# A change to a kernel

A Trainium2 kernel in raw Bass. Each change is traced through the code before it is run; then its result is given, and at the end why.

## The inputs

From the reference program:

~~~python
D_MODEL = 1024
BATCH = 1
SEQ = 1024
DEPTH = 1
DEC_BATCH = 8
DEC_SEQ = 8
PAST_LEN = 2048
PAGE_SIZE = 128
HEAD_DIM = 64
N_RWKV_HEADS = 8
RWKV_WIDTH = N_RWKV_HEADS * HEAD_DIM
N_Q_HEADS = 8
N_KV_HEADS = 2
GROUP = N_Q_HEADS // N_KV_HEADS
ATT_WIDTH = N_Q_HEADS * HEAD_DIM
KV_WIDTH = N_KV_HEADS * HEAD_DIM
MIX_WIDTH = RWKV_WIDTH + ATT_WIDTH
DECAY_LORA = 64
AAA_LORA = 64
GATE_LORA = 128
RWKV_COLS = 3 * RWKV_WIDTH + DECAY_LORA + AAA_LORA + GATE_LORA
IN_COLS = RWKV_COLS + ATT_WIDTH + 2 * KV_WIDTH
RWKV_SPLITS = (RWKV_WIDTH, 2 * RWKV_WIDTH, 3 * RWKV_WIDTH,
               3 * RWKV_WIDTH + DECAY_LORA, 3 * RWKV_WIDTH + DECAY_LORA + AAA_LORA)
WINDOW = 128
ROPE_THETA = 500000.0
ROPE_DIM = HEAD_DIM // 4
D_FF = 2816
N_ADA = 9
NORM_EPS = 1e-5
LNX_EPS = 64e-5
NEG_INF = -1e30
kernel_name = 'hymba_rwkv7_swa_sink_macaron_adaln_step'
~~~

The reference program's inputs, by name, type and shape:

~~~text
x_prompt: float32 [1, 1024, 1024]
x_sample: float32 [8, 8, 1024]
c_prompt: float32 [1, 1024]
c_sample: float32 [8, 1024]
state_wkv: float32 [1, 8, 8, 64, 64]
state_shift: float32 [1, 8, 1792]
cache_k: float32 [1, 8, 128, 2, 64]
cache_v: float32 [1, 8, 128, 2, 64]
w_ada: float32 [1, 1024, 9216]
b_ada: float32 [1, 9216]
norm_ffn1: float32 [1, 1024]
ffn1_w_gu: float32 [1, 1024, 5632]
ffn1_w_down: float32 [1, 2816, 1024]
norm_mix: float32 [1, 1024]
w_in: float32 [1, 1024, 2560]
mu_shift: float32 [1, 1792]
rwkv_w0: float32 [1, 512]
rwkv_w2: float32 [1, 64, 512]
rwkv_a0: float32 [1, 512]
rwkv_a2: float32 [1, 64, 512]
rwkv_g2: float32 [1, 128, 512]
rwkv_k_k: float32 [1, 512]
rwkv_k_a: float32 [1, 512]
rwkv_r_k: float32 [1, 8, 64]
ln_x_w: float32 [1, 512]
ln_x_b: float32 [1, 512]
attn_sinks: float32 [1, 8]
w_out: float32 [1, 1024, 1024]
norm_ffn2: float32 [1, 1024]
ffn2_w_gu: float32 [1, 1024, 5632]
ffn2_w_down: float32 [1, 2816, 1024]
norm_final: float32 [1024]
~~~

## The kernel

This version passes the check below. Parts that the changes do not touch are left out, as marked.

~~~python
from contextlib import ExitStack
import numpy as np
import concourse.bass as bass
from concourse import mybir
F32 = mybir.dt.float32
F32R = mybir.dt.float32r
ALU = mybir.AluOpType
ACT = mybir.ActivationFunctionType
AX = mybir.AxisListType
P = 128
D = 1024
KD = D // P
NP_TOK = 1024
NSEQ = 8
TSEQ = 8
NS_TOK = NSEQ * TSEQ
T = NP_TOK + NS_TOK
D_FF = 2816
# ... lines 19 to 27 left out
TILES = [(0, 368), (368, 368), (736, 352)]
TW = 368
NT = len(TILES)
# ... lines 31 to 50 left out
WT_AT = HL_AT + KD * TB
ACT_AT = WT_AT + 64 * KB
TMP_AT = ACT_AT + 4 * TB
END = 229368
SLOT = 1472
# ... lines 56 to 60 left out
def make_constants():
# ... lines 62 to 73 left out
    before, upto = lo[:, None] < lc[None, :], lo[:, None] <= lc[None, :]
# ... lines 75 to 119 left out
class Core:
    def __init__(self, nc, dram, ctx):
        self.nc, self.dram, self.ctx = nc, dram, ctx
        self.phase_sems = []
        self.psum = [ctx.enter_context(nc.psum_tensor(f"bank{i}", [P, 512], F32)) for i in range(8)]
# ... lines 125 to 148 left out
        self.last = self.at("last", KEPT_AT + 1536, [P, 9, UC])
# ... lines 150 to 163 left out
    def sem(self, name):
        sem = self.nc.alloc_semaphore(name)
        self.phase_sems.append(sem)
        return sem
# ... lines 168 to 177 left out
def per_seq(ap):
    return ap.rearrange("p (s t) -> p s t", t=TSEQ)
def over_tokens(ap):
    return ap.unsqueeze(2).broadcast_to([P, NSEQ, TSEQ])
class Ada:
    def __init__(self, k, name, buffers, bank):
        self.k, self.bank = k, k.psum[bank]
# ... lines 185 to 192 left out
    def product(self, pe, q, b, count):
        pe.wait_ge(self.loaded[b], 16 * count)
        for h in range(2):
            for j in range(4):
                ins = pe.matmul(self.bank[32 * j:32 * j + 32, 0:256], self.k.cT[:, 2 * q + h, :],
                                self.buffers[b][:, h, 256 * j:256 * j + 256], start=(q == 0 and h == 0),
                                stop=(q == 3 and h == 1))
        ins.then_inc(self.used, 1)
# ... lines 201 to 225 left out
class Norm:
    def __init__(self, k, name, i_shift, bank, sq_at, t_at, root_at):
        self.k, self.i_shift = k, i_shift
        self.bank = k.psum[bank:bank + NT]
# ... lines 230 to 240 left out
    def squares(self, act, t, j, after=None):
        a, n = TILES[t]
        if t >= 1:
            act.wait_ge(self.sq_used, 2 * t + j - 1)
        if after is not None:
            act.wait_ge(after, 2 * t + j + 1)
        act.activation(self.sq[j][:, :, 0:n], self.k.x[:, 4 * j:4 * j + 4, a:a + n], ACT.Square).then_inc(self.sq_done, 1)
# ... lines 248 to 290 left out
    def scaled(self, dve, t, inverse_next):
        for c in range(KD):
            self.step(dve, t, c)
            if c == 4 and inverse_next:
                self.inverse(dve, t + 1)
        if t == NT - 1:
            self.samples(dve)
    def low(self, dve, t, c, done):
        a, n = self.spans(t)
        dve.wait_ge(self.hi_done, KD * t + c + 1)
        dve.scalar_tensor_tensor(self.k.hl[:, c, a:a + n], self.t[c % 4][:, 0:n], self.k.mod(self.i_shift, c),
                                 self.k.hh[:, c, a:a + n].bitcast(F32), ALU.add, ALU.subtract).then_inc(done, 1)
# ... lines 303 to 364 left out
def three_passes(pe, out, pairs):
    last = len(pairs) - 1
    for n, (wh, wl, rh, rl) in enumerate(pairs):
        pe.matmul(out, wh, rh, start=(n == 0), stop=False)
        pe.matmul(out, wh, rl, start=False, stop=False)
        ins = pe.matmul(out, wl, rh, start=False, stop=(n == last))
    return ins
def add_gated(dve, k, i_gate, c, tile, bank, scratch):
    a, n = TILES[tile]
    np_ = min(n, NP_TOK - a)
    if isinstance(c, int):
        x, gate = k.x[:, c, :], k.mods[:, i_gate * KD + c, :]
    else:
        x = k.x[:, bass.ds(c, 1), :].rearrange("p o n -> p (o n)")
        gate = k.mods[:, bass.ds(c + i_gate * KD, 1), :].rearrange("p o s -> p (o s)")
    ins = dve.scalar_tensor_tensor(x[:, a:a + np_], bank[:, 0:np_], gate[:, 0:1], x[:, a:a + np_], ALU.mult, ALU.add)
    if np_ < n:
        ins = dve.tensor_tensor(per_seq(scratch), per_seq(bank[:, np_:n]), over_tokens(gate[:, 1:9]), ALU.mult)
# ... lines 383 to 385 left out
class Inputs:
# ... lines 387 to 397 left out
        self.x_turned, self.x_low, self.x_high = (k.sem(n) for n in ("x_turned", "x_low", "x_high"))
# ... lines 399 to 470 left out
    def act(self, act):
        k, norm = self.k, self.norm
        def evac(j):
            n = self.tokens(j)
            act.wait_ge(self.x_turned, j + 1)
            act.copy(k.x[:, 0:4, P * j:P * j + n], k.psum[2 * (j % 2)][:, 0:4 * n].rearrange("p (c t) -> p c t", t=n)
                     ).then_inc(self.x_low, 1)
        def squares(t):
            act.wait_ge(self.x_low, 3 * t + 3)
            norm.squares(act, t, 0)
            act.wait_ge(self.x_high, 3 * t + 3)
            norm.squares(act, t, 1)
# ... lines 483 to 496 left out
    def dve(self, dve):
        k, norm, ada = self.k, self.norm, self.ada
        def evac(j):
            n = self.tokens(j)
            dve.wait_ge(self.x_turned, j + 1)
            dve.tensor_copy(k.x[:, 4:8, P * j:P * j + n], k.psum[2 * (j % 2) + 1][:, 0:4 * n].rearrange("p (c t) -> p c t", t=n)
                            ).then_inc(self.x_high, 1)
# ... lines 504 to 523 left out
OUT_WHOLE = 5
OUT_ORDER = [(n, t) for n in range(OUT_WHOLE) for t in range(NT)] + [(n, t) for t in range(NT) for n in range(OUT_WHOLE, KD)]
class OutWeights:
    SPLITS = (43520, 51712, 28 * KB, 59904)
    def __init__(self, k):
        self.w = k.dram["w_out"][0]
        self.first = k.at("w_out_first", X_AT + 18 * TB, [P, KD, P])
# ... lines 531 to 534 left out
        self.hi_done, self.lo_done = k.sem("w_out_hi_done"), k.sem("w_out_lo_done")
# ... lines 536 to 543 left out
SH = 272
S_TILES = [(SH * t, SH) for t in range(4)]
KH = KD // 2
BLK_W = KH * P
BLK_X = KH * SH
# ... lines 549 to 557 stand in the diff
SNAP_AT = XHI_AT + 7 * 4 * BLK_X
TMP0_AT = SNAP_AT + 5 * 4 * SH
ROOT_AT = TMP0_AT + 4 * BLK_W
SLOT0_AT = WT_AT
SLOT1_HI_AT = SLOT0_AT + 2 * 7 * 4 * BLK_W
SCRATCH_AT = SLOT1_HI_AT + 7 * 4 * BLK_W
# ... lines 564 to 571 left out
def after(eng, sem, n):
    if not isinstance(n, int) or n > 0:
        eng.wait_ge(sem, n)
class BlockNorm:
    W = SH // 4
    def __init__(self, k, name, i_shift, t0, mean_at, spread_banks, sq, roots):
# ... lines 578 to 580 left out
        self.sq_done, self.sq_used, self.root_done, self.inv_done, self.spread_mm, self.xhat_done, self.h_done, self.smp_done = (
            k.sem(f"{name}_{n}") for n in ("sq_done", "sq_used", "root_done", "inv_done", "spread_mm", "xhat_done", "h_done",
                                           "smp_done"))
    def mean(self, t):
        bank, col = self.mean_at[t - self.t0]
        return bank[:, col:col + self.W]
    def squares(self, act, t, j):
        a, n = S_TILES[t]
        q = 2 * (t - self.t0) + j
        after(act, self.sq_used, q - len(self.sq) + 1)
        act.activation(self.sq[q % len(self.sq)][:].rearrange("p (c n) -> p c n", c=KH), self.k.x[:, KH * j:KH * j + KH, a:a + n],
                       ACT.Square).then_inc(self.sq_done, 1)
    def means(self, pe, t, j):
        q, w = 2 * (t - self.t0) + j, self.W
        bank, col = self.mean_at[t - self.t0]
# ... lines 596 to 608 left out
    def spread(self, pe, t, bank=None):
        w = self.W
        bank = bank or self.spread_banks[t - self.t0]
# ... lines 612 to 619 left out
    def shifted(self, act, t, c, out, n_before):
        n = min(SH, NP_TOK - S_TILES[t][0])
        act.wait_ge(self.xhat_done, n_before + 1)
        act.activation(out[:, 0:n], out[:, 0:n], ACT.Identity, scale=self.k.mod(self.i_shift + 1, c),
                       bias=self.k.mod(self.i_shift, c)).then_inc(self.h_done, 1)
    def samples(self, dve, j, block):
        mods, n = self.k.mods, NP_TOK - S_TILES[3][0]
        view = block.rearrange("p (c n) -> p c n", c=KH)[:, :, n:SH].rearrange("p c (s t) -> p c s t", t=TSEQ)
        def over(i):
            return mods[:, i * KD + KH * j:i * KD + KH * j + KH, 1:9].unsqueeze(3).broadcast_to([P, KH, NSEQ, TSEQ])
        dve.drain()
# ... lines 631 to 645 stand in the diff
    SETS = [3, 2, 3, 2, 0, 1, 2, 0, 1, 2]
    EARLY = 4
    LAST = 7
    def __init__(self, k):
        self.k = k
        self.weight = k.at("y_weight", B12_AT, [P, D])
        rows = [k.at(f"y_rows{j}", SLOT0_AT + 4096 * (j - self.EARLY), [P, KD, P]) for j in range(self.EARLY, len(self.TOKENS))]
        self.rows = [k.x[:, :, a:a + n] for a, n in self.TOKENS[:self.EARLY]] + [r[:] for r in rows]
        self.sums = k.at("y_sums", SUMS_AT, [P, len(self.TOKENS), 4])
        self.weight_in, self.x_final, self.turned, self.squared, self.root_done, self.inv_done, self.half_done, self.half_scaled, self.act_scaled, self.rows_done, self.y_out = (
            k.sem(f"y_{n}") for n in ("weight_in", "x_final", "turned", "squared", "root_done", "inv_done", "half_done", "half_scaled", "act_scaled", "rows_done", "y_out"))
    def bank(self, j, h):
        return self.k.psum[(0, 2, 6, 4)[self.SETS[j]] + h][0:self.TOKENS[j][1], :].rearrange("p (c n) -> p c n", n=P)
# ... lines 659 to 662 left out
    def weight_of(self, j, h):
        return self.weight[0:self.TOKENS[j][1], D // 2 * h:D // 2 * h + D // 2].rearrange("p (c n) -> p c n", n=P)
    def turn(self, pe, j, chunks):
        a, n = self.TOKENS[j]
# ... lines 667 to 674 stand in the diff
    def pe_tile(self, pe, j):
        if j >= self.EARLY:
            pe.wait_ge(self.x_final, 1)
        self.set_free(pe, j)
        self.turn(pe, j, range(KD)).then_inc(self.turned, 1)
# ... lines 680 to 691 left out
        return act.activation(self.row(j, h), self.bank(j, h), ACT.Square, accum_out=self.col(j, h))
# ... lines 693 to 697 left out
    def squares(self, act, j):
        act.wait_ge(self.turned, j + 1)
        self.square(act, j, 0)
        self.square(act, j, 1)
        self.root(act, j)
# ... lines 703 to 717 left out
    def half_scale(self, act, j, of):
        act.wait_ge(self.inv_done, j + 1)
        act.activation(self.row(j, 0), of, ACT.Copy, scale=self.col(j, 3)).then_inc(self.act_scaled, 1)
# ... lines 721 to 724 left out
    def scaled(self, dve, j):
        self.inverse(dve, j)
        if j == 0:
            dve.wait_ge(self.weight_in, 16)
        dve.scalar_tensor_tensor(self.row(j, 1), self.bank(j, 1), self.col(j, 3), self.weight_of(j, 1),
                                 ALU.mult, ALU.mult).then_inc(self.rows_done, 1)
# ... lines 731 to 733 left out
    def pool(self, pool):
        pool.wait_ge(self.weight_in, 16)
        for j in range(self.LAST):
            row = self.row(j, 0)
            pool.wait_ge(self.act_scaled, j + 1)
# ... lines 739 to 744 left out
    def sync(self, sp):
        k = self.k
        for j, (a, n) in enumerate(self.TOKENS):
            sp.wait_ge(self.rows_done, j + 1)
            if j < len(self.TOKENS) - 1:
                sp.wait_ge(self.half_scaled, j + 1)
            else:
                sp.wait_ge(self.act_scaled, self.LAST + 1)
# ... lines 753 to 759 left out
def ffn(k, name, w_gu, w_down, i_shift):
    nc = k.nc
    first = i_shift == 0
    i_gate = i_shift + 2
    FC = 2
    NGRP = D_FF // P // FC
    NU = FC * NT
    ND = KD * NT
# ... lines 768 to 777 left out
    scratch = k.at(f"{name}_scratch", TMP_AT + 4 * SLOT, [P, 2, NS_TOK])
# ... lines 779 to 783 left out
    act_done, dn_mm, dn_free = (k.sem(f"{name}_{n}") for n in ("act_done", "dn_mm", "dn_free"))
    gu = w_gu[0].rearrange("(k p) (h f n) -> p f k h n", p=P, h=2, n=P)
    dn = w_down[0].rearrange("(g c p) n -> p g c n", p=P, c=FC)
    if first:
# ... lines 788 to 795 left out
        gate, gate_turned, gate_n = ada, inputs.turned, 2
    else:
        gate, gate_turned, gate_n = Ada(k, "gate2", [WT_AT + 43520], 7), k.psum[7][:, 256:512], 0
        wo, out_scratch = k.w_out, k.at("w_out_scratch", WT_AT + 61440, [P, 2, NS_TOK])
        out_mm, out_free, x_whole = k.sem("w_out_mm"), k.sem("w_out_free"), k.sem("x_whole")
        NOUT = len(OUT_ORDER)
        outputs = Outputs(k)
    LATE = range(1, 4) if first else range(1, 1)
    with nc.Block() as block:
# ... lines 805 to 912 left out
        def _(pe):
# ... lines 914 to 921 left out
            def down(g, t, c, banks=4):
# ... lines 923 to 951 left out
            def group(g, modulation=False):
# ... lines 953 to 1106 left out
        def _(dve):
# ... lines 1108 to 1128 left out
            def summed(g, v, banks=4):
                t, c = v // KD, v % KD
                dve.wait_ge(dn_mm, ND * g + v + 1)
                add_gated(dve, k, i_gate, c, t, k.psum[4 + v % banks], scratch[:, v % 2]).then_inc(dn_free, 1)
            def group(g, modulation=False):
# ... lines 1134 to 1180 left out
            def last_group():
# ... lines 1182 to 1199 left out
                dve.wait_ge(dn_lo_done, NGRP)
                win.high(dve, 0)
                finish_mods(dve, k, 4)
                for v in range(ND):
# ... lines 1204 to 1215 left out
                    dve.wait_ge(dn_mm, ND * g + v + 1)
                    dve.scalar_tensor_tensor(k.x[:, c, a:NP_TOK], bank[:, 0:NP_TOK - a], gate_of[:, 0:1], k.x[:, c, a:NP_TOK],
                                             ALU.mult, ALU.add)
                    dve.tensor_tensor(per_seq(last_scratch[:, c]), per_seq(bank[:, NP_TOK - a:n]), over_tokens(gate_of[:, 1:9]),
                                      ALU.mult).then_inc(dn_free, 1)
# ... lines 1221 to 1230 left out
            dve.sem_inc(dn_free, 4)
# ... lines 1232 to 1234 left out
            if first:
# ... lines 1236 to 1240 left out
                dve.wait_ge(gate.used, 4 * gate_n + 2)
# ... lines 1242 to 1254 left out
def block_ffn(k, name, w_gu, w_down, i_shift):
    nc = k.nc
    i_gate = i_shift + 2
    FC = 2
    NGRP = D_FF // P // FC
    ND = 2 * KD
# ... lines 1261 to 1272 left out
    scratch = k.at(f"{name}_scratch", SCRATCH_AT, [P, 2, NS_TOK])
    x_raw = k.at(f"{name}_x_raw", XLO_AT, [P, 7 * BLK_X])
    x_lo = k.at(f"{name}_x_lo", XLO_AT, [P, 7 * BLK_X], F32R)
    x_hi = k.at(f"{name}_x_hi", XHI_AT, [P, 7 * BLK_X], F32R)
# ... lines 1277 to 1281 left out
    norms = [BlockNorm(k, f"{name}_n0", i_shift, 0, [(k.psum[4], 384), (k.psum[5], 384)], [k.psum[4], k.psum[5]], first_sq,
# ... lines 1283 to 1289 left out
    p1_taken, p5_used, p6_used, p7_used, p2_used, p4_used, c12_done = (
        k.sem(f"{name}_{n}") for n in ("p1_taken", "p5_used", "p6_used", "p7_used", "p2_used", "p4_used", "c12_done"))
    silu1_done, silu2_done, gated1, gated2, high1, high2, act1_done, act2_done, inv_taken = (
        k.sem(f"{name}_{n}") for n in ("silu1_done", "silu2_done", "gated1", "gated2", "high1", "high2", "act1_done", "act2_done",
# ... lines 1294 to 1300 stand in the diff
    wo = k.w_out
    out_mm, out_free, x_whole = k.sem("w_out_mm"), k.sem("w_out_free"), k.sem("x_whole")
    outputs = Outputs(k)
    def w_blk(i):
        return slice(BLK_W * i, BLK_W * i + BLK_W)
    def x_blk(i):
        return slice(BLK_X * i, BLK_X * i + BLK_X)
    def of_unit(g, j):
        return FC * g + j
    def b_blocks(q):
        if q == 0:
            return raw_h[0][:, 0:BLK_X], raw_h[1][:, 0:BLK_X], raw_h[0][:, BLK_X:], raw_h[1][:, BLK_X:]
        return x_raw[:, x_blk(X_B11)], b12[:], x_raw[:, x_blk(X_B21)], x_raw[:, x_blk(X_B22)]
    def chunk_of(q, t, c):
        b11, b12_, b21, b22 = b_blocks(q)
        block = (b11 if c < KH else b21) if t % 2 == 0 else (b12_ if c < KH else b22)
        return block[:, SH * (c % KH):SH * (c % KH) + SH]
# ... lines 1318 to 1331 stand in the diff
            def up_block(out, f, h, half, loaded):
                ks = slice(KH * half, KH * half + KH)
                src = gu[:, f, ks, h] if isinstance(f, int) else gu[:, bass.ds(f, 1), ks, h].rearrange("p o k n -> p (o k) n")
                sp.dma_start(out.rearrange("p (k n) -> p k n", n=P), src).then_inc(loaded, 16)
# ... lines 1336 to 1354 left out
            def next_group(G, g):
                next_up(G, 0, g)
                next_up(G, 1, g)
                sp.wait_ge(dn_mm, ND * G + ND)
                load_dn(g)
            first_up(0)
            gate.load(sp, 8, 0, 0)
            for n in range(2, KD):
                sp.wait_ge(wo.lo_done, n - 1)
                wo.load(sp, n, n % 2, wo.raw[n % 2])
                if 3 <= n <= 5:
                    sp.wait_ge(gate.used, n - 2)
                    gate.load(sp, 8, n - 2, 0)
            sp.wait_ge(k.wkv_out, 16 * (2 * PAIRS + 1))
            sp.wait_ge(out_mm, NT * OUT_WHOLE + 2 * 3 + 1)
            first_up(1)
            for i in (X_B11, X_B22, X_B21):
                wait_x_low(sp, 0, i)
            sp.wait_ge(sum_t4, 1)
            sp.wait_ge(sum_t3, 1)
            load_dn(0)
# ... lines 1376 to 1387 stand in the diff
            def out_low(n):
                pool.wait_ge(wo.hi_done, n + 1)
                pool.tensor_tensor(wo.lo[n % 4], wo.raw[n % 2][:], wo.hi[n % 4].bitcast(F32), ALU.subtract).then_inc(wo.lo_done, 1)
            def pieces(at):
                return [slice(a, a + BLK_W) for a in range(at.start, at.stop, BLK_W)]
            def sum_s3(G, j, tmp=None):
                a21 = up_tmp[j] if tmp is None else tmp
                pool.wait_ge(a1_in[j], 32 * G + 32)
                after(pool, prod_done[W_S3], of_unit(G, j) - 1)
                pool.tensor_tensor(up_raw[j][:, w_blk(W_S3)], up_raw[j][:, w_blk(W_A11)], a21[:], ALU.subtract).then_inc(s3_done, 1)
# ... lines 1398 to 1415 left out
            def group(G):
                up_lows(G, 1)
                sum_s3(G + 1, 0)
                dn_low(G)
                sum_s1(G + 1, 0)
                sum_s3(G + 1, 1)
                up_lows(G + 1, 0)
                sum_s1(G + 1, 1)
            def minus(out, x, y):
# ... lines 1425 to 1440 stand in the diff
                pool.wait_ge(norm.h_done, 2 * KH)
                pool.wait_ge(norm.smp_done, 1)
                pool.wait_ge(prod_done[X_T1], n)
                minus(x_raw[:, x_blk(X_T1)], b12_, b11).then_inc(sum_t1, 1)
                pool.wait_ge(norm.h_done, 3 * KH)
                pool.wait_ge(norm.smp_done, 2)
                pool.wait_ge(prod_done[X_T3], n)
                minus(x_raw[:, x_blk(X_T3)], b22, b12_).then_inc(sum_t3, 1)
                pool.drain()
                minus(x_raw[:, x_blk(X_T2)], b22, x_raw[:, x_blk(X_T1)]).then_inc(sum_t2, 1)
                up_low(NGRP, 0, 0)
                pool.drain()
                pool.wait_ge(norm.h_done, 4 * KH)
                pool.wait_ge(prod_done[X_T4], n)
                minus(x_raw[:, x_blk(X_T4)], b21, x_raw[:, x_blk(X_T2)]).then_inc(sum_t4, 1)
                up_low(NGRP, 0, 1)
            for n in range(1, KD):
                out_low(n)
            sum_s3(0, 0, first_tmp[0])
            sum_s1(0, 0, first_tmp[0])
# ... lines 1461 to 1467 stand in the diff
            up_lows(G, 1)
            sum_s3(G + 1, 0)
            dn_low(G)
# ... lines 1471 to 1480 left out
        def _(pe):
            def product(G, j, i, x_new=None):
# ... lines 1483 to 1502 left out
                for c in range(KH):
                    w, x = slice(BLK_W * i + P * c, BLK_W * i + P * c + P), slice(BLK_X * i + SH * c, BLK_X * i + SH * c + SH)
                    pe.matmul(out, up_hi[j][:, w], x_hi[:, x], start=(c == 0), stop=False)
# ... lines 1506 to 1526 stand in the diff
                for j in range(FC):
                    for i in range(7):
                        product(G, j, i, x_new if j == 0 else None)
                for v in range(ND):
                    down(G, v)
            def output_projection():
                norm = norms[0]
                for v, (n, t) in enumerate(OUT_ORDER):
                    a, w = TILES[t]
                    pe.wait_ge(wo.lo_done, n + 1)
                    if v >= 4:
                        pe.wait_ge(out_free, v - 3)
                    three_passes(pe, k.psum[v % 4][:, 0:w],
                                 [(wo.hi[n % 4][:, c], wo.lo[n % 4][:, c], k.hh[:, c, a:a + w], k.hl[:, c, a:a + w])
                                  for c in range(KD)]).then_inc(out_mm, 1)
                    if v in (4, 6, 8, 10):
                        gate.product(pe, v // 2 - 2, 0, v // 2 - 1)
                    if v == 14:
                        gate.turn(pe, 0, gate_turned)
                    if v in (18, 21):
                        norm.means(pe, v // 3 - 6, 0)
                        norm.means(pe, v // 3 - 6, 1)
                    if v in (19, 22):
                        norm.spread(pe, v // 3 - 6)
# ... lines 1551 to 1557 stand in the diff
            pe.wait_ge(out_free, len(OUT_ORDER))
            for j in range(FC):
                for i in range(7):
                    product(0, j, i, 0 if j == 0 else None)
            early_means()
            with pe.Fori(1, NGRP - 1) as g:
                group(g)
            G = NGRP - 1
            for j in range(FC):
                for i in range(7):
                    product(G, j, i)
                    if j == 0 and i == 5:
                        pe.wait_ge(norms[1].inv_done, 2)
                        norms[1].spread(pe, 2, k.psum[7])
                    if j == 1 and i == 0:
# ... lines 1573 to 1595 stand in the diff
                    outputs.pe_first_half(pe, v - KD + 2)
            outputs.pe_end(pe)
        @block.scalar
        def _(act):
            def take_p1(G, j):
                f = of_unit(G, j)
                act.wait_ge(prod_done[0], f + 1)
                after(act, p2_used, f - 1)
                act.copy(p1s[j][:], prod[0]).then_inc(p1_taken, 1)
            def swish2(G, j):
                act.wait_ge(c12_done, of_unit(G, j) + 1)
                act.activation(prod[3], prod[3], ACT.Silu).then_inc(silu2_done, 1)
            def swish1(G, j):
                act.wait_ge(p2_used, of_unit(G, j) + 1)
                act.wait_ge(act2_done, of_unit(G, j) + 1)
                act.activation(prod[3], p1s[j][:], ACT.Silu).then_inc(silu1_done, 1)
            def high(G, j, half, ready, done):
                act.wait_ge(ready, of_unit(G, j) + 1)
                act.copy(a_hi[:, j, SH * half:SH * half + SH], prod[3]).then_inc(done, 1)
            def second(G, j):
                swish2(G, j)
                high(G, j, 1, gated2, high2)
            def first(G, j):
                swish1(G, j)
                high(G, j, 0, gated1, high1)
            def up_high(G, j, part):
                for sem in ((s1_done, s4_done), (s3_done, s4_done))[part]:
                    act.wait_ge(sem, of_unit(G, j) + 1)
                act.copy(up_hi[j][:, PARTS[part]], up_raw[j][:, PARTS[part]]).then_inc(up_hi_done[part], 1)
            def dn_high(G):
                act.wait_ge(dn_in, 16 * G + 16)
                act.copy(dn_hi[:], dn_raw[:]).then_inc(dn_hi_done, 1)
            def group(G):
                take_p1(G, 0)
                second(G, 0)
# ... lines 1631 to 1639 stand in the diff
                up_high(G + 1, 1, 0)
                up_high(G + 1, 1, 1)
            def x_high(i, of):
                act.copy(x_hi[:, x_blk(i)], of).then_inc(x_hi_done, 1)
            def first_highs():
                b11, _, b21, b22 = b_blocks(0)
                act.wait_ge(out_mm, len(OUT_ORDER))
                act.drain()
                x_high(X_B11, b11)
# ... lines 1649 to 1663 stand in the diff
            def last_of_first_pass():
                G, norm = NGRP - 1, norms[1]
                def shifted(t, chunks, before):
                    for n, c in enumerate(chunks):
                        norm.shifted(act, t, c, chunk_of(1, t, c), before + n)
                take_p1(G, 0)
# ... lines 1670 to 1673 left out
                act.copy(p1s[0][:], k.psum[7][:, 0:SH]).then_inc(inv_taken, 1)
# ... lines 1675 to 1690 left out
                for i, sem in ((X_T3, sum_t3), (X_T2, sum_t2)):
# ... lines 1692 to 1701 left out
            for n in range(1, KD):
                act.wait_ge(wo.raw_in[n % 2], 48 * (n // 2 + 1))
                if n >= 4:
                    act.wait_ge(out_mm, NT * (n - 3))
                act.copy(wo.hi[n % 4], wo.raw[n % 2][:]).then_inc(wo.hi_done, 1)
            act.wait_ge(gate.used, 4)
            for part in range(2):
                up_high(0, 0, part)
            for t in range(2):
                act.wait_ge(x_whole, t + 1)
                act.wait_ge(wo.lo_done, KD)
# ... lines 1713 to 1720 left out
            second(0, 1)
            first(0, 1)
            norms[1].squares(act, 2, 0)
            for j in range(FC):
                for part in range(2):
                    up_high(1, j, part)
# ... lines 1727 to 1757 stand in the diff
            def sum_s2(G, j):
                raw = up_raw[j]
                dve.wait_ge(s3_done, of_unit(G, j) + 1)
                dve.wait_ge(a2_in[j], 32 * G + 32)
                dve.tensor_tensor(raw[:, w_blk(W_S2)], raw[:, w_blk(W_A22)], raw[:, w_blk(W_S3)], ALU.subtract)
            def sum_s4(j):
                raw = up_raw[j]
                dve.drain()
                dve.tensor_tensor(raw[:, w_blk(W_S4)], raw[:, w_blk(W_A12)], raw[:, w_blk(W_S2)], ALU.subtract).then_inc(s4_done, 1)
            def sum12(G, j):
# ... lines 1768 to 1777 left out
            def sum22(G, j):
                dve.wait_ge(prod_done[4], of_unit(G, j) + 1)
                dve.tensor_tensor(vs[:], vs[:], prod[4], ALU.add)
                dve.tensor_tensor(u2s[:], u2s[:], prod[4], ALU.add).then_inc(p7_used, 1)
            def sum11(G, j):
                n = of_unit(G, j) + 1
                dve.wait_ge(prod_done[5], n)
                dve.tensor_tensor(p1s[j][:], p1s[j][:], prod[5], ALU.add).then_inc(p2_used, 1)
            def low(G, j, half, ready, done):
                at = slice(SH * half, SH * half + SH)
                dve.wait_ge(ready, of_unit(G, j) + 1)
                dve.tensor_tensor(a_lo[:, j, at], prod[3], a_hi[:, j, at].bitcast(F32), ALU.subtract).then_inc(done, 1)
            def gated_second(G, j):
                dve.drain()
                dve.wait_ge(silu2_done, of_unit(G, j) + 1)
                dve.tensor_tensor(prod[3], prod[3], vs[:], ALU.mult).then_inc(gated2, 1)
            def gated_first(G, j):
                dve.wait_ge(prod_done[6], of_unit(G, j) + 1)
                dve.tensor_tensor(u2s[:], u2s[:], prod[6], ALU.add).then_inc(p4_used, 1)
                dve.drain()
                dve.wait_ge(silu1_done, of_unit(G, j) + 1)
                dve.tensor_tensor(prod[3], prod[3], u2s[:], ALU.mult).then_inc(gated1, 1)
            def unit(G, j):
                sum12(G, j)
                sum22(G, j)
                gated_second(G, j)
                sum11(G, j)
# ... lines 1805 to 1820 stand in the diff
                        sum_s4(1)
            def x_low(i, of, q=0):
                dve.wait_ge(x_hi_done, x_high_count(q, i))
                dve.tensor_tensor(x_lo[:, x_blk(i)], of, x_hi[:, x_blk(i)].bitcast(F32), ALU.subtract).then_inc(x_lo_done, 1)
            def output_projection():
                norm = norms[0]
                dve.wait_ge(k.x_back, 32)
                for v, (n, t) in enumerate(OUT_ORDER):
# ... lines 1829 to 1834 left out
                    dve.wait_ge(out_mm, v + 1)
                    add_gated(dve, k, 5, n, t, k.psum[v % 4], scratch[:, v % 2]).then_inc(out_free, 1)
                    if n == KD - 1 and t < 2:
                        dve.drain().then_inc(x_whole, 1)
                    if v == 14:
                        sum_s2(0, 0)
                        sum_s4(0)
                    if v == 12:
                        gate.copy(dve, 0)
                    if v == 15:
                        gate.add(dve, 0, i_gate, gate_turned)
# ... lines 1846 to 1852 stand in the diff
                dve.drain()
                dve.tensor_tensor(t2, b22, t1, ALU.subtract).then_inc(sum_t2, 1)
                x_low(X_T1, t1)
# ... lines 1856 to 1867 stand in the diff
                    for c in chunks:
                        norm.xhat(dve, t, c, chunk_of(1, t, c))
                norm.inverse(dve, 2)
                norm.inverse(dve, 3)
                unit(G, 0)
                sum_s2(G + 1, 0)
# ... lines 1874 to 1878 left out
                dve.wait_ge(prod_done[X_B11], n)
                xhats(2, range(0, KH))
                sum12(G, 1)
                dve.wait_ge(prod_done[X_B22], n)
                xhats(3, range(KH, KD))
                norm.samples(dve, 1, x_raw[:, x_blk(X_B22)])
                sum22(G, 1)
                gated_second(G, 1)
                sum11(G, 1)
                low(G, 1, 1, high2, act2_done)
# ... lines 1889 to 1895 stand in the diff
                        sum_s2(G + 1, 1)
                    if v == 10:
                        sum_s4(1)
                    if v == 13:
                        dve.wait_ge(sum_t1, 2)
                        x_low(X_B11, x_raw[:, x_blk(X_B11)], 1)
                for i, before in ((X_T1, (sum_t2,)), (X_T2, (sum_t4,)), (X_B22, (sum_t3,)), (X_T3, ()), (X_B21, ()), (X_T4, ())):
                    for sem in before:
                        dve.wait_ge(sem, 2)
# ... lines 1905 to 1934 stand in the diff
                outputs.scaled(dve, j)
class InWeights:
    def __init__(self, k):
# ... lines 1938 to 1941 left out
        self.first = [k.at(f"w_in_first{j}", WT_AT + 4 * KB * j, [P, KD, P]) for j in range(2)]
# ... lines 1943 to 1947 left out
        self.hi_done, self.lo_done, self.mm_done = (k.sem(f"w_in_{n}_done") for n in ("hi", "lo", "mm"))
# ... lines 1949 to 1953 left out
        f, sem = WIN_ORDER[n], self.loaded[n % 2]
# ... lines 1955 to 1959 left out
    def high(self, dve, n):
        dve.wait_ge(self.loaded[n % 2], 32 * (n // 2 + 1))
        dve.tensor_copy(self.split_of(n)[0][:], self.raw_of(n)[:]).then_inc(self.hi_done, 1)
    def low(self, pool, n):
        hi, lo = self.split_of(n)
        pool.wait_ge(self.hi_done, n + 1)
        pool.tensor_tensor(lo[:], self.raw_of(n)[:], hi[:].bitcast(F32), ALU.subtract).then_inc(self.lo_done, 1)
# ... lines 1967 to 1983 left out
        ins = pe.matmul(bank[32 * t:32 * t + 8, 0:n], k.c("to_rows")[:, 8 * m:8 * m + 8], sq[:, a:a + n],
                        start=(m == 0), stop=(m == PAIRS - 1))
# ... lines 1986 to 1991 left out
        ins = row_to_heads(k, pe, banks[t], m, t, rows)
    return ins
def rwkv_keys(k, win, u_last, max_done, ss_done, t_done, o_done, kk_ready, last_done):
# ... lines 1995 to 2004 left out
    sum_done, exp_done, b_done, bonus_in, bonus_mm, bonus_done, scaled = (
        k.sem(f"pr_{n}") for n in ("sum_done", "exp_done", "b_done", "bonus_in", "bonus_mm", "bonus_done", "scaled"))
# ... lines 2007 to 2036 left out
    def tensor_part(pe, turn_last):
# ... lines 2038 to 2057 left out
        def back(q):
# ... lines 2059 to 2212 left out
def input_projection(k):
# ... lines 2214 to 2224 left out
    hi_done, lo_done, mm_done = win.hi_done, win.lo_done, win.mm_done
# ... lines 2226 to 2235 left out
    zeroed, tab_in, roped, sink_in, v_mm, v_done, rows_done, v_out = (
# ... lines 2237 to 2252 left out
    def bank(n, t):
        return k.psum[3 + t] if n == 1 else k.psum[t]
# ... lines 2255 to 2271 left out
    with k.nc.Block() as block:
# ... lines 2273 to 2348 left out
        def _(pe):
            def product(n, t):
# ... lines 2351 to 2598 left out
        def _(dve):
# ... lines 2600 to 2603 left out
            def add_previous(n, t):
# ... lines 2605 to 2615 left out
                if t == 2:
                    second = TILES[1][0]
# ... lines 2618 to 2711 left out
        self.bank = [k.psum[2 * s + n] for n in range(2)]
# ... lines 2713 to 2748 left out
def rwkv_heads(k):
# ... lines 2750 to 2804 left out
    def unit(i):
        t, m = FINISH[i]
        a, n = FTILES[t]
        return m, a, n, slice(32 * t, 32 * t + 8)
# ... lines 2809 to 2821 left out
    with k.nc.Block() as block:
        @block.gpsimd
        def _(pool):
# ... lines 2825 to 2866 left out
            def low(i):
                pool.wait_ge(f_hi, i + 1)
                pool.tensor_tensor(tokens(k.hl, i), tokens(k.u, i), tokens(k.hh, i).bitcast(F32), ALU.subtract).then_inc(f_lo, 1)
# ... lines 2870 to 2887 left out
        def _(pe):
# ... lines 2889 to 3039 left out
            def back(i):
# ... lines 3041 to 3050 left out
            def gate(i):
# ... lines 3052 to 3185 left out
        def _(dve):
# ... lines 3187 to 3235 left out
            def scaled(i):
                dve.wait_ge(f_back, i + 1)
                m, a, n, _ = unit(i)
                o = tokens(k.u, i)
                dve.scalar_tensor_tensor(o, o, k.p2("ln_x_w", m), work_bank(i)[:, 0:n], ALU.mult, ALU.mult).then_inc(f_scaled, 1)
# ... lines 3241 to 3329 left out
        def _(act):
# ... lines 3331 to 3351 left out
            def high(i):
                act.wait_ge(f_out, i + 1)
                act.copy(tokens(k.hh, i), tokens(k.u, i)).then_inc(f_hi, 1)
# ... lines 3355 to 3481 left out
~~~

## The check

Each version is built for the chip and then run in the instruction-level simulator with its race detector on. The run must end, and the outputs must be finite and agree with the reference within bounds. A version can fail by a data race, a semaphore race, a deadlock, NaN or inf, wrong values, a read of memory that it has not written, or a refusal by the build. The simulator fills memory that was never written with NaN and refuses most reads of bytes that still belong to an earlier tile.

## Change 1, to the kernel above

~~~diff
--- before.py
+++ after.py
@@ -549,9 +549,8 @@
 PRODUCTS = ("p1", "p5", "p6", "p3", "p7", "p2", "p4")
 W_A11, W_S1, W_S2, W_S4, W_S3, W_A12, W_A22 = range(7)
 X_B11, X_T1, X_T2, X_B22, X_T3, X_B21, X_T4 = range(7)
-HIGH_ORDER = ((X_B11, X_T1, X_B22, X_T2, X_B21, X_T4, X_T3), (X_B11, X_T1, X_B22, X_T3, X_T2, X_B21, X_T4))
-LOW_ORDER = ((X_B11, X_T1, X_T2, X_T4, X_T3), (X_B11, X_T1, X_T2, X_B22, X_T3, X_B21, X_T4))
-LOW_POOL = (X_B22, X_B21)
+HIGH_ORDER = ((X_B11, X_T1, X_B22, X_T2, X_B21, X_T3, X_T4), (X_B11, X_T1, X_B22, X_T3, X_T2, X_B21, X_T4))
+LOW_ORDER = ((X_B11, X_T1, X_T2, X_B22, X_T3, X_B21, X_T4), (X_B11, X_T1, X_T2, X_B22, X_T3, X_B21, X_T4))
 PARTS = (slice(0, 4 * BLK_W), slice(4 * BLK_W, 7 * BLK_W))
 XLO_AT = HH_AT
 XHI_AT = XLO_AT + 7 * 4 * BLK_X
@@ -631,15 +630,16 @@
         dve.tensor_tensor(view, view, over(self.i_shift + 1), ALU.mult)
         dve.drain()
         dve.tensor_tensor(view, view, over(self.i_shift), ALU.add).then_inc(self.smp_done, 1)
-def add_gated_to(dve, k, i_gate, c, tile, bank, scratch):
+def add_gated_to(dve, k, i_gate, c, tile, bank):
     a, n = tile
     np_ = min(n, NP_TOK - a)
     x, gate = k.x[:, c, :], k.mods[:, i_gate * KD + c, :]
+    if np_ < n:
+        dve.tensor_tensor(per_seq(bank[:, np_:n]), per_seq(bank[:, np_:n]), over_tokens(gate[:, 1:9]), ALU.mult)
     ins = dve.scalar_tensor_tensor(x[:, a:a + np_], bank[:, 0:np_], gate[:, 0:1], x[:, a:a + np_], ALU.mult, ALU.add)
     if np_ < n:
-        ins = dve.tensor_tensor(per_seq(scratch), per_seq(bank[:, np_:n]), over_tokens(gate[:, 1:9]), ALU.mult)
         dve.drain()
-        dve.tensor_tensor(x[:, NP_TOK:T], x[:, NP_TOK:T], scratch, ALU.add)
+        ins = dve.tensor_tensor(x[:, NP_TOK:T], x[:, NP_TOK:T], bank[:, np_:n], ALU.add)
     return ins
 class Outputs:
     TOKENS = [(0, 128), (128, 128), (256, 128), (384, 128), (816, 96), (912, 96), (1008, 80), (512, 104), (616, 104), (720, 96)]
@@ -667,8 +667,8 @@
         for c in chunks:
             ins = pe.transpose(self.bank(j, c // 4)[:, c % 4], self.k.x[:, c, a:a + n], self.k.c("ident"))
         return ins
-    def set_free(self, pe, j):
-        before = [i for i in range(j) if self.SETS[i] == self.SETS[j]]
+    def set_free(self, pe, j, every=False):
+        before = [i for i in range(j) if every or self.SETS[i] == self.SETS[j]]
         if before:
             pe.wait_ge(self.rows_done, before[-1] + 1)
             pe.wait_ge(self.act_scaled, before[-1] + 1)
@@ -1294,7 +1294,7 @@
                                        "inv_taken"))
     dn_mm, dn_free = k.sem(f"{name}_dn_mm"), k.sem(f"{name}_dn_free")
     sum_t1, sum_t2, sum_t3, sum_t4 = (k.sem(f"{name}_sum_t{n}") for n in range(1, 5))
-    x_hi_done, x_lo_done, x_lo_pool = (k.sem(f"{name}_x_{n}") for n in ("hi_done", "lo_done", "lo_pool"))
+    x_hi_done, x_lo_done = (k.sem(f"{name}_x_{n}") for n in ("hi_done", "lo_done"))
     gu = w_gu[0].rearrange("(k p) (h f n) -> p f k h n", p=P, h=2, n=P)
     dn = w_down[0].rearrange("(g c p) n -> p g c n", p=P, c=FC)
     gate, gate_turned = Ada(k, "gate2", [SLOT0_AT + 28 * BLK_W], 7), k.psum[7][:, 256:512]
@@ -1318,14 +1318,11 @@
     def x_high_count(q, i):
         return 7 * q + HIGH_ORDER[q].index(i) + 1
     def wait_x_low(eng, q, i):
-        if q == 0 and i in LOW_POOL:
-            eng.wait_ge(x_lo_pool, LOW_POOL.index(i) + 1)
-        else:
-            eng.wait_ge(x_lo_done, len(LOW_ORDER[0]) * q + LOW_ORDER[q].index(i) + 1)
+        eng.wait_ge(x_lo_done, 7 * q + LOW_ORDER[q].index(i) + 1)
     def down_tile(q, v):
         return S_TILES[2 * q + 1 - v // KD]
-    def down_bank(v, last):
-        return k.psum[4 + (v % 2 if last and v >= KD else v % 3)]
+    def down_bank(v, banks):
+        return k.psum[4 + v % banks]
     with nc.Block() as block:
         @block.sync
         def _(sp):
@@ -1376,12 +1373,12 @@
             with sp.Fori(0, NGRP - 1) as g:
                 next_group(g, g + 1)
             next_group(NGRP - 1, 0)
-            with sp.Fori(0, NGRP - 1) as g:
-                next_group(g + NGRP, g + 1)
             for sem in (sum_t1, sum_t3):
                 sp.wait_ge(sem, 2)
             sp.dma_start(outputs.weight[:], k.dram["norm_final"].rearrange("(o n) -> o n", o=1).broadcast_to([P, D])
                          ).then_inc(outputs.weight_in, 16)
+            with sp.Fori(0, NGRP - 1) as g:
+                next_group(g + NGRP, g + 1)
             outputs.sync(sp)
         @block.gpsimd
         def _(pool):
@@ -1425,16 +1422,6 @@
                 for a in range(0, BLK_X, 2 * SH):
                     ins = pool.tensor_tensor(out[:, a:a + 2 * SH], x[:, a:a + 2 * SH], y[:, a:a + 2 * SH], ALU.subtract)
                 return ins
-            def x_low(i, of):
-                pool.wait_ge(x_hi_done, x_high_count(0, i))
-                minus(x_lo[:, x_blk(i)], of, x_hi[:, x_blk(i)].bitcast(F32)).then_inc(x_lo_pool, 1)
-            def first_sums():
-                b11, b12_, b21, b22 = b_blocks(0)
-                pool.wait_ge(norms[0].h_done, 2 * KD)
-                pool.wait_ge(out_mm, len(OUT_ORDER))
-                minus(x_raw[:, x_blk(X_T3)], b22, b12_).then_inc(sum_t3, 1)
-                x_low(X_B22, b22)
-                x_low(X_B21, b21)
             def second_sums():
                 b11, b12_, b21, b22 = b_blocks(1)
                 n, norm = FC * NGRP, norms[1]
@@ -1461,7 +1448,6 @@
             up_lows(0, 0)
             sum_s3(0, 1, first_tmp[1])
             sum_s1(0, 1, first_tmp[1])
-            first_sums()
             with pool.Fori(0, NGRP - 1) as g:
                 group(g)
             G = NGRP - 1
@@ -1506,21 +1492,20 @@
                     pe.matmul(out, up_hi[j][:, w], x_lo[:, x], start=False, stop=False)
                     ins = pe.matmul(out, up_lo[j][:, w], x_hi[:, x], start=False, stop=(c == KH - 1))
                 ins.then_inc(prod_done[i], 1)
-            def down(G, v, last=False):
+            def down(G, v, banks=4, back=None):
                 a = SH * (1 - v // KD)
                 if v == 0:
                     pe.wait_ge(dn_lo_done, G + 1)
                     pe.wait_ge(act2_done, FC * G + FC)
                 elif v == KD:
                     pe.wait_ge(act1_done, FC * G + FC)
-                if last and v >= KD:
-                    pe.wait_ge(dn_free, ND * G + v - 1)
-                elif v >= 3:
-                    pe.wait_ge(dn_free, ND * G + v - 2)
+                back = banks if back is None else back
+                if v >= back:
+                    pe.wait_ge(dn_free, ND * G + v - back + 1)
                 else:
                     after(pe, dn_free, ND * G)
                 c = v % KD
-                three_passes(pe, down_bank(v, last)[:, 0:SH],
+                three_passes(pe, down_bank(v, banks)[:, 0:SH],
                              [(dn_hi[:, f, P * c:P * c + P], dn_lo[:, f, P * c:P * c + P], a_hi[:, f, a:a + SH], a_lo[:, f, a:a + SH])
                               for f in range(FC)]).then_inc(dn_mm, 1)
             def group(G, x_new=None):
@@ -1551,7 +1536,7 @@
             def early_means():
                 norm = norms[1]
                 for v in range(ND):
-                    down(0, v)
+                    down(0, v, 3)
                     if v in (4, 7, 10, 13):
                         norm.means(pe, 2 + (v // 3 - 1) // 2, (v // 3 - 1) % 2)
             output_projection()
@@ -1573,23 +1558,30 @@
                         pe.wait_ge(inv_taken, 1)
                         norms[1].spread(pe, 3, k.psum[7])
             for v in range(ND):
-                down(G, v)
+                down(G, v, 3)
             pe.wait_ge(norms[1].xhat_done, 2 * KD)
             group(NGRP, 1)
-            with pe.Fori(NGRP + 1, 2 * NGRP - 1) as g:
+            with pe.Fori(NGRP + 1, 2 * NGRP - 3) as g:
                 group(g)
+            for G in (2 * NGRP - 3, 2 * NGRP - 2):
+                pe.wait_ge(dn_free, ND * G)
+                for j in range(FC):
+                    for i in range(7):
+                        product(G, j, i)
+                        if i == 1:
+                            outputs.pe_tile(pe, FC * (G - 2 * NGRP + 3) + j)
+                outputs.set_free(pe, FC * (G - 2 * NGRP + 3) + 2, True)
+                for v in range(ND):
+                    down(G, v)
             G = 2 * NGRP - 1
-            pe.wait_ge(dn_free, ND * G)
             for j in range(FC):
                 for i in range(7):
                     product(G, j, i)
-                    if i in (1, 5):
-                        outputs.pe_tile(pe, 2 * j + i // 5)
-            outputs.set_free(pe, 4)
-            pe.wait_ge(outputs.rows_done, outputs.EARLY)
-            pe.wait_ge(outputs.act_scaled, outputs.EARLY)
             for v in range(ND):
-                down(G, v, True)
+                if v < KD:
+                    down(G, v, 3)
+                else:
+                    down(G, v, 2, 3 if v < KD + 2 else 2)
                 if v in (KD + 1, KD + 3, KD + 5):
                     outputs.pe_tile(pe, 4 + (v - KD - 1) // 2)
                 if v >= KD + 5:
@@ -1631,9 +1623,8 @@
                 dn_high(G)
                 first(G, 0)
                 take_p1(G, 1)
-                swish2(G, 1)
+                second(G, 1)
                 up_high(G + 1, 0, 0)
-                high(G, 1, 1, gated2, high2)
                 swish1(G, 1)
                 up_high(G + 1, 0, 1)
                 high(G, 1, 0, gated1, high1)
@@ -1649,15 +1640,15 @@
                 act.wait_ge(sum_t1, 1)
                 x_high(X_T1, x_raw[:, x_blk(X_T1)])
                 x_high(X_B22, b22)
+                up_high(0, 1, 0)
                 act.wait_ge(sum_t2, 1)
                 x_high(X_T2, x_raw[:, x_blk(X_T2)])
-                up_high(0, 1, 0)
-                take_p1(0, 0)
                 x_high(X_B21, b21)
+                act.wait_ge(sum_t3, 1)
+                x_high(X_T3, x_raw[:, x_blk(X_T3)])
                 act.wait_ge(sum_t4, 1)
                 x_high(X_T4, x_raw[:, x_blk(X_T4)])
-                act.wait_ge(sum_t3, 1)
-                x_high(X_T3, x_raw[:, x_blk(X_T3)])
+                take_p1(0, 0)
                 up_high(0, 1, 1)
                 second(0, 0)
                 first(0, 0)
@@ -1727,31 +1718,41 @@
                 if j == 0:
                     norms[1].squares(act, 2, 1)
                     norms[1].squares(act, 3, 0)
-            norms[1].squares(act, 3, 1)
+                    norms[1].squares(act, 3, 1)
             act.wait_ge(norms[1].sq_used, 4)
             norms[1].roots(act, 2)
             norms[1].roots(act, 3)
             with act.Fori(1, NGRP - 1) as g:
                 group(g)
             last_of_first_pass()
-            with act.Fori(NGRP, 2 * NGRP - 1) as g:
+            with act.Fori(NGRP, 2 * NGRP - 3) as g:
                 group(g)
+            for G in (2 * NGRP - 3, 2 * NGRP - 2):
+                n = FC * (G - 2 * NGRP + 3)
+                take_p1(G, 0)
+                second(G, 0)
+                dn_high(G)
+                first(G, 0)
+                outputs.squares(act, n)
+                take_p1(G, 1)
+                outputs.half_scale(act, n, outputs.bank(n, 0))
+                second(G, 1)
+                up_high(G + 1, 0, 0)
+                swish1(G, 1)
+                up_high(G + 1, 0, 1)
+                high(G, 1, 0, gated1, high1)
+                outputs.squares(act, n + 1)
+                outputs.half_scale(act, n + 1, outputs.bank(n + 1, 0))
+                up_high(G + 1, 1, 0)
+                up_high(G + 1, 1, 1)
             G = 2 * NGRP - 1
             take_p1(G, 0)
-            outputs.squares(act, 0)
             second(G, 0)
+            dn_high(G)
             first(G, 0)
-            dn_high(G)
-            outputs.half_scale(act, 0, outputs.bank(0, 0))
-            outputs.squares(act, 1)
             take_p1(G, 1)
-            outputs.half_scale(act, 1, outputs.bank(1, 0))
-            outputs.squares(act, 2)
             second(G, 1)
             first(G, 1)
-            outputs.half_scale(act, 2, outputs.bank(2, 0))
-            outputs.squares(act, 3)
-            outputs.half_scale(act, 3, outputs.bank(3, 0))
             outputs.act_end(act)
         @block.vector
         def _(dve):
@@ -1805,16 +1806,16 @@
                 low(G, j, 1, high2, act2_done)
                 gated_first(G, j)
                 low(G, j, 0, high1, act1_done)
-            def summed(G, q, v, last=False):
+            def summed(G, q, v, banks=4):
                 dve.wait_ge(dn_mm, ND * G + v + 1)
-                return add_gated_to(dve, k, i_gate, v % KD, down_tile(q, v), down_bank(v, last), scratch[:, v % 2]).then_inc(dn_free, 1)
-            def group(G, q):
+                return add_gated_to(dve, k, i_gate, v % KD, down_tile(q, v), down_bank(v, banks)).then_inc(dn_free, 1)
+            def group(G, q, banks=4):
                 unit(G, 0)
                 sum_s2(G + 1, 0)
                 sum_s4(0)
                 unit(G, 1)
                 for v in range(ND):
-                    summed(G, q, v)
+                    summed(G, q, v, banks)
                     if v == 8:
                         sum_s2(G + 1, 1)
                     if v == 10:
@@ -1846,7 +1847,9 @@
                         finish_mods(dve, k, i_gate)
             def first_sums():
                 b11, b12_, b21, b22 = b_blocks(0)
-                t1, t2, t4 = (x_raw[:, x_blk(i)] for i in (X_T1, X_T2, X_T4))
+                t1, t2, t3, t4 = (x_raw[:, x_blk(i)] for i in (X_T1, X_T2, X_T3, X_T4))
+                sum_s2(0, 1)
+                sum_s4(1)
                 dve.wait_ge(norms[0].h_done, 2 * KD)
                 dve.tensor_tensor(t1, b12_, b11, ALU.subtract).then_inc(sum_t1, 1)
                 x_low(X_B11, b11)
@@ -1856,12 +1859,11 @@
                 dve.drain()
                 dve.tensor_tensor(t4, b21, t2, ALU.subtract).then_inc(sum_t4, 1)
                 x_low(X_T2, t2)
-                sum_s2(0, 1)
-                sum_s4(1)
+                x_low(X_B22, b22)
+                dve.tensor_tensor(t3, b22, b12_, ALU.subtract).then_inc(sum_t3, 1)
+                x_low(X_T3, t3)
+                x_low(X_B21, b21)
                 x_low(X_T4, t4)
-                dve.wait_ge(sum_t3, 1)
-                x_low(X_T3, x_raw[:, x_blk(X_T3)])
-                dve.wait_ge(x_lo_pool, len(LOW_POOL))
             def last_of_first_pass():
                 G, n, norm = NGRP - 1, FC * NGRP, norms[1]
                 def xhats(t, chunks):
@@ -1889,7 +1891,7 @@
                 gated_first(G, 1)
                 low(G, 1, 0, high1, act1_done)
                 for v in range(ND):
-                    summed(G, 0, v)
+                    summed(G, 0, v, 3)
                     if v < KH:
                         xhats(2, (KH + v,))
                     if v == 8:
@@ -1905,30 +1907,40 @@
                     x_low(i, x_raw[:, x_blk(i)], 1)
             output_projection()
             first_sums()
-            with dve.Fori(0, NGRP - 1) as g:
+            group(0, 0, 3)
+            with dve.Fori(1, NGRP - 1) as g:
                 group(g, 0)
             last_of_first_pass()
-            with dve.Fori(NGRP, 2 * NGRP - 1) as g:
+            with dve.Fori(NGRP, 2 * NGRP - 3) as g:
                 group(g, 1)
+            for G in (2 * NGRP - 3, 2 * NGRP - 2):
+                for j in range(FC):
+                    sum12(G, j)
+                    sum22(G, j)
+                    gated_second(G, j)
+                    sum11(G, j)
+                    low(G, j, 1, high2, act2_done)
+                    gated_first(G, j)
+                    low(G, j, 0, high1, act1_done)
+                    outputs.scaled(dve, FC * (G - 2 * NGRP + 3) + j)
+                    if j == 0:
+                        sum_s2(G + 1, 0)
+                        sum_s4(0)
+                for v in range(ND):
+                    summed(G, 1, v)
+                    if v == 8:
+                        sum_s2(G + 1, 1)
+                    if v == 10:
+                        sum_s4(1)
             G = 2 * NGRP - 1
             for j in range(FC):
-                if j:
-                    outputs.scaled(dve, 1)
-                sum12(G, j)
-                sum22(G, j)
-                gated_second(G, j)
-                sum11(G, j)
-                low(G, j, 1, high2, act2_done)
-                outputs.scaled(dve, 2 * j)
-                gated_first(G, j)
-                low(G, j, 0, high1, act1_done)
-            outputs.scaled(dve, 3)
+                unit(G, j)
             for v in range(ND):
-                summed(G, 1, v, True)
+                summed(G, 1, v, 3 if v < KD else 2)
                 if v >= KD - 1:
                     dve.drain().then_inc(outputs.x_final, 1)
-                if v in (KD + 3, KD + 5, KD + 7):
-                    outputs.scaled(dve, 4 + (v - KD - 3) // 2)
+                if v in (KD + 4, KD + 6, KD + 7):
+                    outputs.scaled(dve, {4: 4, 6: 5, 7: 6}[v - KD])
             for j in range(outputs.LAST, len(outputs.TOKENS)):
                 outputs.weighted(dve, j)
             for j in range(outputs.LAST, len(outputs.TOKENS)):
~~~

### Trace

1. Hunks, in order.
 - HIGH_ORDER and LOW_ORDER get new orders; LOW_POOL goes.
 - `add_gated_to` scales the sample columns in the PSUM bank instead of in scratch.
 - `set_free` gains `every`.
 - Semaphore `x_lo_pool` goes; `wait_x_low` uses only `x_lo_done`.
 - `down_bank(v, banks)` is `psum[4 + v % banks]`.
 - SP loads `y_weight` before the second-pass loop.
 - Pool loses `first_sums`; DVE takes over T3 and the lows of B22 and B21.
 - PE `down` gains `banks=4` and `back`. Group 0 and group 10 use 3 banks, the rest 4, and the last group 3 then 2.
 - Output tiles 0 to 3 move from group 21 into groups 19 and 20, on PE, ACT and DVE.
 - ACT reorders `second`, the first highs and `squares(3, 1)`.
 - DVE's `summed` takes `banks`, and the final `scaled` calls move.

2. First sums. ACT's new order is B11, T1, B22, T2, B21, T3, T4, which equals HIGH_ORDER[0]. DVE's lows run B11, T1, T2, B22, T3, B21, T4, which equals LOW_ORDER[0]. Can they lock? DVE posts sum_t1, sum_t2 and sum_t4 early. Its `x_low(X_T2, t2)` needs high count 4, and ACT reaches that after `up_high(0, 1, 0)`. That call needs s4_done of unit 1, which DVE now produces first through `sum_s2(0, 1)` and `sum_s4(1)`. T3 is posted after the low of B22 (high count 3), and ACT waits for it only at its sixth high. No cycle appears.

3. Removed with Pool's `first_sums`: waits on `h_done >= 2 * KD` and on `out_mm`. DVE keeps the first in `dve.wait_ge(norms[0].h_done, 2 * KD)`. It has passed the second in its projection loop, `dve.wait_ge(out_mm, v + 1)` up to the last v. So DVE's writes over the old hh/hl bytes follow the last projection matmul. T3 reads b22 and b12_ from raw_h, and SP's `load_dn(0)` still waits for sum_t3, sum_t4 and the low blocks.

4. `add_gated_to`: the in-place multiply has a single PSUM input, an fp32 output and an SBUF gate. The later add takes one PSUM input and one SBUF input. The Trainium skill allows VectorE one tensor input from PSUM and 4-byte writes there, so both are legal. The `dve.drain()` stands between the multiply and the add that reads its result, and dn_free now rides on the last reader of the bank.

5. Bank 7 joins the downs. In group 0 (3 banks on both sides) it stays out of use. From group 1 PE and DVE both default to 4. Does group 1's first use of bank 7 (v = 3) meet the norm's means? It follows `act2_done` of group 1, which needs ACT's group 1, and ACT runs `norms[1].roots` before that loop. In group 10 PE's spread into psum[7] follows `norms[1].inv_done >= 2`, which DVE posts after summing all of group 9. Group 11 comes after `xhat_done, 2 * KD`. Each change of bank count between groups is covered because v < back waits for `ND * G`.

6. Weight load. SP waits for sum_t1 and sum_t3 at 2, then writes B12. Pool's T1 and T3 are the readers of b12_ in the second pass, and `next_group(NGRP - 1, 0)` is already issued, so the inputs the second sums need do not wait behind this.

7. Groups 19 and 20, with NGRP = 11. PE waits `dn_free >= 16 * 19`, so banks 4 to 7 are empty. Tile 0 (set 3) takes banks 4 and 5, tile 1 (set 2) takes 6 and 7. Then `set_free(2, True)` waits for rows_done and act_scaled at 2 before the downs. ACT: `squares(n)`, `take_p1(G, 1)`, then `half_scale(n)`, which needs inv_done from DVE's `scaled(n)`. DVE reaches that after unit 0's `low`, whose high1 ACT has already posted. For n + 1, ACT squares after `high(G, 1, 0)`, and DVE's `scaled(n + 1)` comes after its matching low. It runs through. Tokens 0 to 511 lie in S_TILES 0 and 1, finished in the first pass, so the moved tiles read final x. In group 20 tiles 2 and 3 repeat this with rows_done at 4.

8. The last group, G = 21, ND * G = 336. DVE: `summed(G, 1, v, 3 if v < KD else 2)`. PE: `down(G, v, 3)` for v < 8, then `down(G, v, 2, 3 if v < KD + 2 else 2)`.
 Banks: v = 0..7 use 4, 5, 6, 4, 5, 6, 4, 5; v = 8 uses 4, v = 9 uses 5, v = 10 uses 4.
 The wait is `dn_free >= ND * G + v - back + 1`.
 - v = 6, back 3: 336 + 4, items 0 to 3 freed; bank 4 was item 3's. Correct.
 - v = 8, back 3: 336 + 6, items 0 to 5 freed. Bank 4 was last written by item 6, which is not covered.
 - v = 9, back 3: 336 + 7, items 0 to 6 freed. Bank 5 was last written by item 7, which is not covered.
 - v = 10, back 2: 336 + 9, items 0 to 8. Correct.
 The old text waited `ND * G + v - 1` for v >= KD, which at v = 8 is 7 and covers item 6.

9. Does another wait order v = 8 after item 6's read? At v == KD PE waits `act1_done, FC * G + FC`; DVE posts that in `unit(G, 1)`, before any `summed` of this group. `outputs.pe_tile` with its x_final wait comes only after down 9. `three_passes` holds no wait. PE is in order with its own item 6 matmuls, but that does not order DVE's reads. So when dn_free reaches 342, after item 5, PE may start v = 8 with `start=True` into psum[4][:, 0:272], just as DVE starts item 6, reading the same columns (and, as q = 1 tile 3 carries the samples, writing its sample columns in place). Items 7 and 9 on bank 5 are alike. The Trainium skill states that TensorE writing and VectorE accessing the same bank and quadrant together is a collision, and the engines are ordered only by semaphores.

10. Remaining places: tile 6 takes banks 6 and 7 at v = 13; bank 6's item 5 is long freed by then. DVE's `scaled(4)` at v = 12 follows the summed that frees item 12, so PE's `dn_free` wait at v = 14 (needs items 0 to 12) is not held by it. No deadlock there.

11. Weighing: the earlier reorderings close on printed waits. The `back` of 3 at v = 8 and 9 leaves two pairs of accesses to banks 4 and 5 unordered, on every schedule. Should the detector report it, it comes before any wrong output is compared. The forecast is a data race in PSUM between PE's down 8 and DVE's sum of item 6.

Verdict before the run: it fails with a data race (chance of passing: 5 in 100).

### Result

The version failed with a data race.

~~~text
PsumBankConflict: PSUM bank conflict (core 0): PE WRITE(bank4) and the earlier DVE READ(bank4) both use PSUM bank 4, partitions 0-31, and nothing orders them: the earlier instruction is DVE instruction #2864 and engine PE is only synchronized with DVE instructions through #2862.
Prior Instruction I-19300 : DVE TensorScalarPtr out=[dt.float32@x_57_set+7344:[[8704, 128], [1, 208]]] in=[dt.float32@bank4_set:[[512, 128], [1, 208]], dt.float32@mods_50_set+630:[[648, 128], [1, 1]], dt.float32@x_57_set+7344:[[8704, 128], [1, 208]]] op0=AluOpType.mult reverse0=False op1=AluOpType.add reverse1=False apply_transpose=False is_tensor_scalar_addr=False is_scalar_tensor_tensor=True is_tensor_tensor_scan=False negate_second_output=False 
Current Instruction I-17586 :  PE Matmult wait:S[f2_dn_free]>=342 out=[dt.float32@bank4_set:[[512, 128], [1, 272]]] in=[dt.float32r@f2_a_hi_13755_set:[[1088, 128], [1, 272]], dt.float32r@f2_dn_hi_13754_set:[[2048, 128], [1, 128]]] start_tensor_calc=True stop_tensor_calc=False tile_size=(128, 128) tile_position=(0, 0) 
~~~

## Trying a fix

Steps 8 and 9 found this fault. The message's wait of 342 is down 8 in `f2`; the DVE read of `bank4` at `x` offset 7344 (chunk 6, column 816) is item 6. Down 9 on bank 5 needs the same cure: `back` of 2.

~~~diff
--- before.py
+++ after.py
@@ -1582,5 +1582,5 @@
                     down(G, v, 3)
                 else:
-                    down(G, v, 2, 3 if v < KD + 2 else 2)
+                    down(G, v, 2)
                 if v in (KD + 1, KD + 3, KD + 5):
                     outputs.pe_tile(pe, 4 + (v - KD - 1) // 2)
~~~

With `back` equal to 2, down 8 waits for 343 and down 9 for 344, which cover items 6 and 7; items 10 to 15 keep their waits. DVE's sums 6 and 7 need only downs already issued, so no cycle arises. The bank counts still match on both engines. The remaining risk is a second fault hidden in the output tail, where `pe_first_half`, `pe_end` and `act_end` are left out. Chance of passing: 85 in 100.

The patched version passed the check.

The patched version passed in the simulator, and it was not run on a chip. The run confirms the order for banks 4 and 5, though no run tested down 8 and down 9 apart. The patch cures the fault: each gets the least count that covers its bank's last reader. It gives up only the wait of one item less at those two downs, and `back` stays in `down` with no caller that passes it.

## Why change 1 failed

A TensorE write that reuses a PSUM bank has to be ordered after the last access to the same bank and quadrant by another engine; here only the wait on `dn_free` gives that order. The rule comes from the code's count of frees and the message's "nothing orders them". Before the change, `pe.wait_ge(dn_free, ND * G + v - 1)` for `v >= KD` protected these lines.

A chip would be at risk too (not run): by the Trainium skill's page on PSUM, a TensorE write and a VectorE access overlapping in one bank and quadrant raise `PSUM_COLLISION`, and nothing holds the two apart.

The trace in hindsight. Steps 8 and 9 decided it, and their counts hold when recounted.

The pair on bank 5 named in step 9 is not in the message, and no run showed it alone. The patched version orders it as well.

Step 5 rests partly on left-out lines for where the means of the second norm lie. The patched version keeps that bank use and those reorderings, so its pass settles them for the simulator only.

To carry over. When a ring of PSUM banks changes size mid-loop, list the bank of each item across the switch and check that each write is ordered after the last reader of that same bank, not just after the item a fixed distance back.
